# A change to a kernel

A Trainium2 kernel in Tile. Each change is traced through the code before it is run; then its result is given, and at the end why.

## The inputs

From the reference program:

~~~python
D_MODEL = 1024
BATCH = 1
SEQ = 128
DEPTH = 1
DEC_BATCH = 1
DEC_SEQ = 1024
PAST_LEN = 128
GRID_W = 64
MIX_WIDTH = D_MODEL
LRU_WIDTH = MIX_WIDTH // 2
LRU_BLOCKS = 8
LRU_BLOCK_W = LRU_WIDTH // LRU_BLOCKS
LRU_CONV_WIDTH = 4
LRU_CONV_PAD_LEFT = 2
LRU_C = 8.0
RET_WIDTH = MIX_WIDTH - LRU_WIDTH
RET_HEADS = 4
RET_HEAD_DIM = RET_WIDTH // RET_HEADS
RET_CHUNK = 128
IN_WIDTH = 2 * LRU_WIDTH + 4 * RET_WIDTH
FFN_HIDDEN = ((8 * D_MODEL // 3 + 127) // 128) * 128
FFN_CONV_WIDTH = 3
N_MOD = 6
EPS = 1e-6
kernel_name = 'hymba_rglru_retention_convffn_dit_step'
~~~

The reference program's inputs, by name, type and shape:

~~~text
x_prompt: float32 [1, 128, 1024]
x_sample: float32 [1, 1024, 1024]
state_lru_fw: float32 [1, 1, 512]
state_lru_bw: float32 [1, 1, 512]
state_ret_fw: float32 [1, 1, 4, 128, 128]
state_ret_bw: float32 [1, 1, 4, 128, 128]
c: float32 [1, 1024]
c_ctx: float32 [1024]
norm1_w: float32 [1, 1024]
w_mod: float32 [1, 1024, 6144]
b_mod: float32 [1, 6144]
w_in: float32 [1, 1024, 3072]
lru_conv_w: float32 [1, 4, 512]
lru_conv_b: float32 [1, 512]
lru_wa_fw: float32 [1, 8, 64, 64]
lru_ba_fw: float32 [1, 512]
lru_wx_fw: float32 [1, 8, 64, 64]
lru_bx_fw: float32 [1, 512]
lru_lambda_fw: float32 [1, 512]
lru_wa_bw: float32 [1, 8, 64, 64]
lru_ba_bw: float32 [1, 512]
lru_wx_bw: float32 [1, 8, 64, 64]
lru_bx_bw: float32 [1, 512]
lru_lambda_bw: float32 [1, 512]
ret_decay_fw: float32 [1, 4]
ret_decay_bw: float32 [1, 4]
ret_gn_w: float32 [1, 512]
w_out: float32 [1, 1024, 1024]
norm2_w: float32 [1, 1024]
ffn_w_gate: float32 [1, 1024, 2816]
ffn_w_up: float32 [1, 1024, 2816]
ffn_conv_w: float32 [1, 3, 3, 2816]
ffn_conv_b: float32 [1, 2816]
ffn_w_down: float32 [1, 2816, 1024]
final_norm_w: float32 [1024]
~~~

## The kernel

This version passes the check below. Parts that the changes do not touch are left out, as marked.

~~~python
import numpy as np
import concourse.bass as bass
import concourse.tile as tile
from concourse import mybir
F32 = mybir.dt.float32
F32R = mybir.dt.float32r
BF16 = mybir.dt.bfloat16
AF = mybir.ActivationFunctionType
ALU = mybir.AluOpType
MUL, ADD, SUB = ALU.mult, ALU.add, ALU.subtract
D = 1024
T = 1152
NB = 3
BW = 384
NT = 9
KD = 8
LW = 512
FH = 2816
NF = 22
# ... lines 20 to 26 stand in the diff
SEQ = ('c1 m0 p0 x0 h0 m1 x1 h1 m2 x2 w1 c0 m3 x3 m4 x4 w2 m5 x5 l0 m6 x6 w3 p1 m7 x7 | '
       'y0 s0 t1 y1 s1 t2 l1 y2 s2 t3 y3 s3 t4 y4 s4 t5 y5 s5 t6 y6 s6 t7 y7 s7 t8 t0')
WARM, NU, CD = 4, 14, 1
PIN0 = True
PIN1 = False
PINH = True
PINS = False
G0 = 0
ND = (0, 6)
CPIN = ()
M0 = 9
FB = (6, 0, 1)
EXTRA = ((4, 'l', 0), (20, 'g', 0))
PA, PB = (), ()
PINL = True
PRE = (10, 300, 100)
PM = [(m, k) for m in (1, 2, 3) for k in range(0, 8, 2)]
TORD = (1, 2, 3, 0, 4, 5, 6, 7, 8)
ORDER = ("R0 L0 R0 L0 R0 L0 R0 R0 R1 L1 L0 R1 R0 L1 L1 R1 R1 R1 R1 L2 "
         "R2 L1 R2 L2 R2 R3 L2 R2 R2 R2 R3 L3 R3 R3 L3 R3 L3 R3 L2 L3")
FIRST = (0, 12, 16, 8)
class Rot:
    def __init__(self, views):
        self.v, self.i = views, -1
    def __call__(self):
        self.i += 1
        return self.v[self.i % len(self.v)]
def body(tc, I, O):
    nc = tc.nc
    V, S, G, PE, Q = nc.vector, nc.scalar, nc.gpsimd, nc.tensor, nc.sync
    from contextlib import ExitStack
    ctx = ExitStack()
    with ctx:
        cp_ = ctx.enter_context(tc.tile_pool(name="cst", bufs=1))
        wp = ctx.enter_context(tc.tile_pool(name="wp", bufs=1))
        hp = ctx.enter_context(tc.tile_pool(name="hp", bufs=16))
        pp = ctx.enter_context(tc.tile_pool(name="pp", bufs=1, space=bass.MemoryType.PSUM))
        dp = ctx.enter_context(tc.tile_pool(name="dp", bufs=1, space=bass.MemoryType.DRAM))
        ps = pp.tile([128, 8, 512], F32, name="ps")
        ysc = dp.tile([NT, KD, 128, 128], F32, name="ysc")
        x2sc = dp.tile([NT, 128, D], F32, name="x2sc")
        rvec = dp.tile([2, 4, 128], F32, name="rvec")
        tvec = dp.tile([4, 256], F32, name="tvec")
        mrow = dp.tile([2, 2, D], F32, name="mrow")
        hsc = dp.tile([6, 128, D], F32, name="hsc")
        asc = dp.tile([NF, 128, T], F32, name="asc")
# ... lines 73 to 80 left out
        def wr():
            return wp.tile([128, 1024], F32, name="wr", tag="wr", bufs=4)
        def wh():
            return wp.tile([128, 1024], F32R, name="wh", tag="wh", bufs=3)
        def wl():
            return wp.tile([128, 1024], F32R, name="wl", tag="wl", bufs=3)
        def wg():
            return wp.tile([128, 1024], F32, name="wg", tag="g", bufs=2)
        def wt():
            return wp.tile([128, 1024], F32, name="wt", tag="wt", bufs=2)
        def ht_(n=U, dt=F32R, name="h", h0=0):
            return hp.tile([128, HW], dt, name=name, tag="h")[:, h0:h0 + n]
        pj = tc.tile_pool(name="pj", bufs=1)
        pq = pj.__enter__()
        def u_(name, n=U, dt=F32):
            return pq.tile([128, n], dt, name=name, tag="u", bufs=NU)
        def t_(name, n, bufs):
            return pq.tile([128, n], F32, name=name, tag=name, bufs=bufs)
        Ac1, Bc1, rcol, ecol, negsp, halfsp, mc = (
            t_(n, w, 1) for n, w in (("Ac1", 16), ("Bc1", 16), ("rcol", 28), ("ecol", 28), ("negsp", 8), ("halfsp", 8), ("mc", 64)))
        def pc(o, n=1):
            return par[:, o:o + n]
        hh = [ht_(U + 2, name="hh", h0=HW - U - 2) for _ in range(KD)]
        hl = [ht_(U + 2, name="hl", h0=HW - U - 2) for _ in range(KD)]
# ... lines 105 to 109 left out
        sbk = Rot([6, 7])
        def mm(out, l, r, start, stop):
            PE.matmul(out, l, r, start=start, stop=stop, skip_group_check=True)
        after, last_load = None, [None]
        def prep(src, n=1024, new=None):
            with tc.high_priority(offset=PREP):
                raw, h, l = (a()[:, :n] for a in new or (wr, wh, wl))
                with tc.issue_after(after) if after else ExitStack():
                    last_load[0] = Q.dma_start(raw, src)
                S.activation(h, raw, AF.Copy)
                G.tensor_tensor(l, raw, h.bitcast(F32), SUB)
            return h, l
        def cols(b, shift):
            return slice(b * BW, (b + 1) * BW) if not shift else slice(0 if b == 0 else 2 + b * BW, 2 + (b + 1) * BW)
        def gemm_T(b0, w, xh, xl, shift=False):
            h, l = (a.rearrange("p (k m) -> p k m", m=128) for a in w)
            nk = len(xh)
# ... lines 127 to 146 left out
        def y_load(k):
            xb[k] = t_(*YT[k])
            with order():
                return Q.dma_start(xb[k], I["xt"][k, :, :BW])
# ... lines 151 to 158 left out
        def tok_load(t):
            raw = wg()
# ... lines 161 to 173 left out
        for _ in range(WARM):
# ... lines 175 to 178 left out
        PREP = 0
# ... lines 180 to 194 left out
        def wl_load(i):
            raw = wr()
# ... lines 197 to 212 left out
        def decays():
            sm = t_("sf", 128, 1)
            lamdec = pc(P_LAM, 16)
            na, y, s, s2, p = (sm[:, 16 * i:16 * i + 16] for i in range(1, 6))
# ... lines 217 to 238 left out
        def mod_dot(dst, k, raw, rows, junk, pin=False, cs=(1, 0), pool=()):
# ... lines 240 to 253 left out
        def scale(k, c, pin=False):
# ... lines 255 to 257 left out
        def shift(k):
            mod_dot(Bc1, k, msh[k], crow, mj(), pool=(0,) if k in PB else ())
            sh, bm = cond(Bc1, k), pc(P_BM + 8 + k)
            S.activation(hh[k][:, 0:2], sh, AF.Identity, bias=bm)
            V.scalar_tensor_tensor(hl[k][:, 0:2], sh, bm, hh[k][:, 0:2].bitcast(F32), ADD, SUB)
        def modulate(k, c, src, lo, hi, pin=False):
# ... lines 264 to 269 left out
        def norm(blks, b):
            n = len(blks)
            t0, nt = 3 * blks[0], 3 * n
# ... lines 273 to 293 left out
        def m_finish(kind, c, dst, cs, pin=False):
# ... lines 295 to 303 left out
        def part(k, js, blks, bank, by_tile):
            prod = [(j, i, w, x) for j in js for i, (w, x) in enumerate(zip((0, 0, 1), (hh, hl, hh)))]
            prod = [p + (blk,) for p in (prod if by_tile else sorted(prod, key=lambda q: q[1])) for blk in blks]
# ... lines 307 to 319 left out
        for k in range(KD):
# ... lines 321 to 323 left out
            if k < KD - 1:
                wf_prep(k + 1)
            if k >= CD:
                scale(k - CD, 0, True)
            part(k, range(4), (1, 2), lambda j, blk: 2 * j + blk - 1, k == KD - 1)
        wx_prep(0)
        loads(seq[1])
        for k in range(KD - CD, KD):
            scale(k, 0)
        for j, kind in enumerate("xkvq"):
            early[FIRST[j]] = [u_(kind + "0") for _ in range(2 if kind == "x" else 1)]
        FK = tuple(zip(FIRST, "xkvq", (0,) * 4)) + EXTRA
        def raw_out(i, b):
            S.activation(early[i][-1][:, BW:].rearrange("p (b n) -> p b n", b=2), ps[:, b:b + 2, 2:BW + 2], AF.Copy)
        for j in range(4):
            raw_out(FIRST[j], 2 * j)
        for n, (i, kind, c) in enumerate(EXTRA):
            for k in range(KD):
# ... lines 342 to 351 left out
        for k in range(KD):
            part(k, range(6), (0,), lambda j, blk: B0[j], k == KD - 1)
# ... lines 354 to 356 left out
        def complete(j):
# ... lines 358 to 360 left out
            cs = m_const(i, kind, c, ps[:, b, 0:2])
            V.tensor_tensor(dst[-1][:, :BW], ps[:, b, 2:BW + 2], SS[:, :BW], MUL)
            V.tensor_tensor(dst[-1][:, BW:], dst[-1][:, BW:], SS[:, BW:], MUL)
            if i in FIRST:
                m_finish(kind, c, dst, cs)
            else:
                late[i] = (kind, c, dst, cs)
# ... lines 368 to 370 left out
        for _ in range(G0):
            gb()
        vec = t_("sf", 128, 1)[:, 0:16]
        V.tensor_scalar(vec[:, 0:4], rcol[:, 4:8], pc(P_DL), None, ADD)
# ... lines 375 to 377 left out
        b = sbk()
        PE.transpose(ps[0:16, b, 0:128], vec, ident)
        vrow = t_("so", 128, 1)
        V.tensor_copy(vrow[0:16, :], ps[0:16, b, 0:128])
        for i in range(2):
            Q.dma_start(tvec[:, i * 128:(i + 1) * 128], vrow[4 * i:4 * i + 4, :])
            Q.dma_start(rvec[i], vrow[8 + 4 * i:12 + 4 * i, :])
        def mtile(i, kind, c):
            if i in early:
                if i in late:
                    m_finish(*late[i], pin=PINL)
                return early[i]
            dst = [u_(kind) for _ in range(2 if kind == "x" else 1)]
            w = prep(I["win"][i])
            g = gb()
            gemm_T(g, w, hh, hl, True)
            cs = m_const(i, kind, c, ps[:, g, 0:2])
            V.tensor_tensor(b3(dst[-1]), ps[:, g:g + NB, 2:BW + 2], b3(SS), MUL)
            m_finish(kind, c, dst, cs)
            return dst
        def mod_bg(m, k, dst, rows, junk, raw, pin=False):
            with tc.issue_after(after) if after and m < 4 else ExitStack():
                Q.dma_start(raw, I["wm"][m, k])
            mod_dot(dst, k, raw, rows, junk, pin, pool=(0,) if (m, k) in PM else ())
        def mod_gate(g, grow):
# ... lines 403 to 409 stand in the diff
        todo = [(m, k) for m in (1, 2, 3) for k in range(KD)]
        def mod_step():
            if not todo:
                return
            m, k = todo.pop(0)
            with tc.high_priority(offset=PREP):
                mod_bg(m, k, (Bc2, Ac2, gcol)[m - 1], crow, mj(), wg(), True)
            if m == 1:
                V.tensor_scalar(cond(Bc2, k), cond(Bc2, k), pc(P_BM + 16 + k), None, ADD)
            elif m == 2:
                V.tensor_scalar(cond(Ac2, k), cond(Ac2, k), b1c[:, 8 + k:9 + k], pc(P_N2 + k), ADD, MUL)
        def lru(c):
            wgt = prep(I["wgate"][c], 512)
            xc, lx = mtile(c, "x", c)
            cw = [pc(P_CW + 4 * j + c) for j in range(4)]
            for j in (0, 1, 3):
                for lo, hi in ((0, 128), (128, T)):
                    s, e = (lo + 2 - j, hi) if j < 2 else (lo, hi - 1)
                    V.scalar_tensor_tensor(xc[:, s:e], lx[:, s + j - 2:e + j - 2], cw[j], xc[:, s:e], MUL, ADD)
            xh, xl = u_("xh", dt=F32R), u_("xl", dt=F32R)
            S.activation(xh, xc, AF.Copy)
            V.tensor_tensor(xl, xc, xh.bitcast(F32), SUB)
            yield
            gw = [a.rearrange("p (g m) -> p g m", m=128) for a in wgt]
            def gate(i, dst):
                g = gb()
                gemm_T(g, (gw[0][:, i, :], gw[1][:, i, :]), [xh], [xl])
                S.activation(b3(dst), psg(g), AF.Sigmoid, bias=pc(P_GB + 4 * i + c))
            bufs = []
            for d in range(2):
                bufs.append((u_("P"), u_("Q")))
                gate(2 * d, bufs[d][0])
                gate(2 * d + 1, bufs[d][1])
            yield
            for d in range(2):
                P, Qq = bufs[d]
                Tt = u_("T")
                ns, hs = negsp[:, 4 * d + c:4 * d + c + 1], halfsp[:, 4 * d + c:4 * d + c + 1]
                h0 = pc(P_H0 + 4 * d + c)
                S.activation(Tt, P, AF.Tanh, scale=hs)
                S.activation(P, P, AF.Exp, scale=ns)
                V.tensor_tensor(Qq, Qq, xc, MUL)
                V.scalar_tensor_tensor(Tt, P, 1.0, Tt, ADD, MUL)
                V.scalar_tensor_tensor(P, Tt, 2.0, Tt, SUB, MUL)
                S.activation(P, P, AF.Sqrt, scale=-1.0)
                V.tensor_scalar(Tt, Tt, -1.0, 1.0, MUL, ADD)
                V.tensor_tensor(Qq, Qq, P, MUL)
                if d == 0:
                    V.tensor_tensor_scan(P[:, 0:128], Tt[:, 0:128], Qq[:, 0:128], 0.0, MUL, ADD)
                    V.tensor_tensor_scan(P[:, 128:], Tt[:, 128:], Qq[:, 128:], h0, MUL, ADD)
                    V.tensor_copy(nlru[:, c:c + 1], P[:, 0:1])
                else:
                    V.tensor_tensor_scan(P[:, 0:128][:, ::-1], Tt[:, 0:128][:, ::-1], Qq[:, 0:128][:, ::-1],
                                         0.0, MUL, ADD)
                    V.tensor_tensor_scan(P[:, 128:][:, ::-1], Tt[:, 128:][:, ::-1], Qq[:, 128:][:, ::-1],
                                         h0, MUL, ADD)
                    V.tensor_copy(nlru[:, 4 + c:5 + c], P[:, 127:128])
            Pf, Pb = bufs[0][0], bufs[1][0]
            V.tensor_tensor(Pf, Pf, Pb, ADD)
# ... lines 469 to 471 left out
            Q.dma_start(ysc[:, 2 * c].rearrange("t p i -> p t i"), Pf.rearrange("p (t i) -> p t i", i=128))
            yield
        def ret(h):
# ... lines 475 to 479 left out
            msk = t_("msk", BW, 1)
            tv = tvec[h:h + 1, :]
            Q.dma_start(msk[:, 0:128], bass.AP(tensor=tv.tensor, offset=tv.offset, ap=[[1, 128], [1, 128]]))
            for i in range(2):
                Q.dma_start(msk[:, 128 * (i + 1):128 * (i + 2)], rvec[i, h:h + 1].to_broadcast([128, 128]))
# ... lines 485 to 533 left out
            for blk in range(3):
                b = sbk()
                for i in range(3):
                    t = 3 * blk + i
                    mm(ps[:, b, i * 128:(i + 1) * 128], tl(RK, t), tl(RQ, t), True, True)
                am, qf, qb = t_("am", BW, 1), t_("qf", BW, 1), t_("qb", BW, 1)
                r3 = lambda v: v.rearrange("p (c n) -> p c n", n=128)
                V.tensor_tensor(r3(am), r3(ps[:, b, 0:BW]), bc(mT[:, ::-1]), MUL)
                qs = RQ[:, blk * BW:(blk + 1) * BW]
                V.tensor_tensor(r3(qf), r3(qs), bc(hf), MUL)
                V.tensor_tensor(r3(qb), r3(qs), bc(hb), MUL)
                bo = sbk()
                for i in range(3):
                    t = 3 * blk + i
                    c = t - 1
                    o = ps[:, bo, i * 128:(i + 1) * 128]
                    mm(o, tl(am, i), tl(RVN, t), True, c < 0)
                    if c >= 0:
                        mm(o, tl(qb, i), SB[:, c], False, False)
                        mm(o, tl(qf, i), SF[:, c], False, True)
                on = t_("kb", BW, 2)
                bnst, bnag, gsc = t_("bnst", 18, 2), t_("bnag", 6, 2), t_("gsc", 8, 2)
                ag = bnag.rearrange("p (c n) -> p c n", n=2)
                for i in range(3):
                    st = bnst[:, 6 * i:6 * i + 6]
                    V.bn_stats(st, ps[:, bo, i * 128:(i + 1) * 128])
                    V.bn_aggr(bnag[:, 2 * i:2 * i + 2], st)
                var, rstd = gsc[:, 0:3], gsc[:, 3:6]
                V.tensor_scalar(var, ag[:, :, 1], EPS, None, ADD)
                G.tensor_tensor(rstd, var, mh[:, 0:3], ALU.pow)
                for i in range(3):
                    V.tensor_scalar(tl(on, i), ps[:, bo, i * 128:(i + 1) * 128], bnag[:, 2 * i:2 * i + 1],
                                    rstd[:, i:i + 1], SUB, MUL)
                b = sbk()
                for i in range(3):
                    PE.transpose(ps[:, b, i * 128:(i + 1) * 128], tl(on, i), ident)
                sl = slice(blk * BW, (blk + 1) * BW)
                V.scalar_tensor_tensor(RG[:, sl], ps[:, b, 0:BW], pc(P_GN + h), RG[:, sl], MUL, MUL)
                Q.dma_start(ysc[3 * blk:3 * blk + 3, 2 * h + 1].rearrange("t p i -> p t i"),
                            RG[:, sl].rearrange("p (t i) -> p t i", i=128))
            yield
        gens = {"LR"[i] + str(c): f(c) for c in range(4) for i, f in enumerate((lru, ret))}
        for i, g in enumerate(ORDER.split()):
            PREP = PRE[1] if i >= PRE[0] else PRE[2]
            next(gens[g])
# ... lines 579 to 581 left out
        Q.dma_start(O["nlru"], nlru)
        mod_gate(0, t_("so", 128, 1))
        g1 = [wg(), wg()]
        pj.__exit__(None, None, None)
        fpc = tc.tile_pool(name="fp", bufs=1)
        fp = fpc.__enter__()
        xb0 = [fp.tile([128, KD, BW], F32R, name="xb%d" % i) for i in range(2)]
        xq = {q: [fp.tile([128, 4, BW], F32R, name="x%s%d" % (q, i)) for i in range(2)] for q in ("11", "21", "22")}
        woh = [ht_(D, name="woh") for _ in range(KD)]
        wol = [ht_(D, name="wol") for _ in range(KD)]
        Y = {}
        def y_load(t, part):
            if part == 0:
                Y[t] = (wh(), wl())
            y, (h, l) = wr(), Y[t]
            sl = slice(0, 768) if part == 0 else slice(768, 1024)
            ks = slice(0, 6) if part == 0 else slice(6, 8)
            Q.dma_start(y[:, sl].rearrange("p (k i) -> p k i", i=128), ysc[t, ks].rearrange("k p i -> p k i"))
            S.activation(h[:, sl], y[:, sl], AF.Copy)
            V.tensor_tensor(l[:, sl], y[:, sl], h[:, sl].bitcast(F32), SUB)
        def wo_prep(k):
            raw = wr()
            Q.dma_start(raw, I["wout"][k])
            S.activation(woh[k], raw, AF.Copy)
            G.tensor_tensor(wol[k], raw, woh[k].bitcast(F32), SUB)
        def nat(pair, xh, xl, w_h, w_l, first, last, hs=(0, 1)):
            for h in hs:
                for i, (a, w) in enumerate(((xh, w_h), (xh, w_l), (xl, w_h))):
                    mm(ps[:, pair + h, :], a, w[:, h * 512:(h + 1) * 512], first and i == 0, last and i == 2)
        def y_mm(t, k, pair):
# ... lines 612 to 620 stand in the diff
                            g1[c].rearrange("p (h n) -> p h n", h=2), MUL)
            V.tensor_tensor(xv, xv, tm, ADD)
            Q.dma_start(x2sc[t], xv)
            ss, rs = stat[:, t:t + 1], stat[:, 16 + t:17 + t]
            S.activation(tm, xv, AF.Square, accum_out=ss)
            V.tensor_scalar(ss, ss, 1.0 / D, EPS, MUL, ADD)
            G.tensor_tensor(rs, ss, mh[:, 0:1], ALU.pow)
            V.tensor_scalar(tm, xv, rs, None, MUL)
            ht = fp.tile([128, KD, 128], F32, name="ht", tag="ht")
            for q in range(2):
                b = sbk()
                for i in range(4):
                    k = 4 * q + i
                    PE.transpose(ps[:, b, i * 128:(i + 1) * 128], tm[:, k * 128:(k + 1) * 128], ident)
                for i in range(4):
                    k = 4 * q + i
                    S.activation(ht[:, k], ps[:, b, i * 128:(i + 1) * 128], AF.Identity,
                                 bias=Bc2[:, 8 * c + k:8 * c + k + 1], scale=Ac2[:, 8 * c + k:8 * c + k + 1])
            sl = slice(t % 3 * 128, (t % 3 + 1) * 128)
            parts = {0: ((xb0, ht),), 1: ((xq["11"], ht[:, 0:4]), (xq["21"], ht[:, 4:8])), 2: ((xq["22"], ht[:, 4:8]),)}
# ... lines 641 to 649 stand in the diff
        for t in range(3):
            pairs[t] = pr()
            y_load(t, 0)
        for k in range(6):
            wo_prep(k)
            for t in range(3):
                y_mm(t, k, pairs[t])
        wo_prep(6)
        wo_prep(7)
        for t in range(3):
            y_load(t, 1)
            for k in (6, 7):
                y_mm(t, k, pairs[t])
# ... lines 663 to 834 stand in the diff
            part = stat[:, 30:32]
            xv = n_("xv", 3)
            Q.dma_start(xv, x2sc[t])
            dst = O["yp"] if t == 0 else O["ys"][(t - 1) * 128:t * 128]
            tm, sq = n_("tm", 3), n_("sq")
            w = D // halves
            for h in range(halves):
                sl = slice(h * w, (h + 1) * w)
                with tc.high_priority(offset=EV):
                    V.tensor_tensor(hv(tm[:, sl]), ps[:, pair + h * (halves - 1):pair + h + 3 - halves, :],
                                    hv(g2[0 if t == 0 else 1][:, sl]), MUL)
                    V.tensor_tensor(tm[:, sl], tm[:, sl], xv[:, sl], ADD)
                S.activation(sq[:, sl], tm[:, sl], AF.Square, scale=1.0 / 32,
                             accum_out=ss if halves == 1 else part[:, h:h + 1])
            if halves > 1:
                V.scalar_tensor_tensor(ss, part[:, 0:1], EPS, part[:, 1:2], ADD, ADD)
            else:
                V.tensor_scalar(ss, ss, EPS, None, ADD)
            G.tensor_tensor(rs, ss, mh[:, 0:1], ALU.pow)
            for h in range(halves):
# ... lines 855 to 876 stand in the diff
                        Q.dma_start(g2[c], mrow[1, c:c + 1].to_broadcast([128, D]))
# ... lines 878 to 884 stand in the diff
    col = lambda a, n: np.asarray(a).reshape(n, 128).T
    d = {}
    d["x"] = np.concatenate([f["x_prompt"][0], f["x_sample"][0]], 0)
    d["xt"] = d["x"].T.reshape(8, 128, T)
    par = np.zeros((128, NP), np.float32)
    def put(o, a):
        par[:, o:o + a.shape[1]] = a
    put(P_N1, col(f["norm1_w"][0], 8))
    put(P_N2, col(f["norm2_w"][0], 8))
    put(P_CW, col(f["lru_conv_w"][0], 16))
    put(P_CB, col(f["lru_conv_b"][0], 4))
    for i, n in enumerate(("lru_ba_fw", "lru_bx_fw", "lru_ba_bw", "lru_bx_bw")):
        put(P_GB + 4 * i, col(f[n][0], 4))
    for i, s in enumerate(("fw", "bw")):
        put(P_LAM + 4 * i, col(f["lru_lambda_" + s][0], 4))
        put(P_H0 + 4 * i, col(f["state_lru_" + s][0, 0], 4))
    put(P_LAM + 8, np.repeat(np.concatenate([f["ret_decay_fw"], f["ret_decay_bw"]], 1), 128, axis=0))
    put(P_GN, col(f["ret_gn_w"][0], 4))
    bm = f["b_mod"][0].reshape(6, D)
    for i, m in enumerate((1, 0, 3, 4)):
        put(P_BM + 8 * i, col(bm[m], 8))
    put(P_FW, f["ffn_conv_w"][0].reshape(9, NF, 128).transpose(2, 1, 0).reshape(128, 9 * NF))
    put(P_FB, col(f["ffn_conv_b"][0], NF))
# ... lines 908 to 911 left out
    for i, m in enumerate((2, 5)):
# ... lines 913 to 916 left out
    wm = f["w_mod"][0].reshape(D, 6, 8, 128).transpose(1, 2, 3, 0)
    d["wm"] = wm[[1, 3, 4, 2, 5]]
    d["wms"] = wm[0]
    d["crow"] = np.concatenate([f["c_ctx"], f["c"][0]]).reshape(1, 2 * D)
    d["win"] = f["w_in"][0].reshape(8, 128, 24, 128).transpose(2, 1, 0, 3).reshape(24, 128, 1024)
    d["wfirst"] = d["win"][list(FIRST)].reshape(4, 128, 4, 2, 128).transpose(2, 1, 3, 0, 4).reshape(4, 128, 1024)
    wg = np.zeros((4, 128, 4, 128), np.float32)
    for i, n in enumerate(("lru_wa_fw", "lru_wx_fw", "lru_wa_bw", "lru_wx_bw")):
        for b in range(8):
            s = 64 * (b % 2)
            wg[b // 2, s:s + 64, i, s:s + 64] = f[n][0, b]
    d["wgate"] = wg.reshape(4, 128, 512)
    d["sret"] = np.stack([f["state_ret_fw"][0, 0], f["state_ret_bw"][0, 0]])
    d["wout"] = f["w_out"][0].reshape(2, 4, 128, D).transpose(1, 0, 2, 3).reshape(8, 128, D)
    g, u = (f[n][0].reshape(8, 128, NF, 128).transpose(2, 1, 0, 3).reshape(NF, 128, 1024)
            for n in ("ffn_w_gate", "ffn_w_up"))
    d["wffn"] = np.stack([g, u], 1)
    d["wdown"] = f["ffn_w_down"][0].reshape(NF, 128, D)
    d["fnw"] = f["final_norm_w"].reshape(1, D)
    return {k: np.ascontiguousarray(v) for k, v in d.items()}
def kernel(**inputs):
# ... lines 938 to 941 left out
    I = {n: nc.dram_tensor("in_" + n, a.shape, mybir.dt.from_np(a.dtype), kind="ExternalInput").ap()
         for n, a in arrays.items()}
    O = {n: nc.dram_tensor("out_" + n, s, F32, kind="ExternalOutput").ap() for n, s in _OUTS.items()}
    with tile.TileContext(nc, schedule_with_timeline_sim=True) as tc:
        body(tc, I, O)
# ... lines 947 to 951 left out
~~~

## The check

Each version is built for the chip and then run in the instruction-level simulator with its race detector on. The run must end, and the outputs must be finite and agree with the reference within bounds. A version can fail by a data race, a semaphore race, a deadlock, NaN or inf, wrong values, a read of memory that it has not written, or a refusal by the build. The simulator fills memory that was never written with NaN and refuses most reads of bytes that still belong to an earlier tile. Tile gives a tile its slot at its first write; tiles of one tag take their slots in the order in which the code first writes them, while other ready work may be reordered; a deadlock over slots is found when the kernel is built.

## Change 1, to the kernel above

~~~diff
--- before.py
+++ after.py
@@ -20,7 +20,7 @@
 EPS = 1e-6
 U = T
 HW = U + 16
-FW, EV, FD = 200, 150, 100
+EV, AD, TP = 150, 4, 300
 P_N1, P_N2, P_CW, P_CB, P_GB, P_LAM, P_H0, P_GN = 0, 8, 16, 32, 36, 52, 385, 68
 P_BM, P_FW, P_FB, P_NE, P_DL, P_C, P_BG = 72, 104, 302, 324, 352, 353, 369
 NP = 393
@@ -403,7 +403,7 @@
             for c in range(2):
                 v = gcol[:, 8 * c:8 * c + 8]
                 V.tensor_tensor(v, v, pc(P_BG + 8 * g, 8), ADD)
-            b = sbk()
+            b = 3 if g else sbk()
             PE.transpose(ps[0:16, b, 0:128], gcol, ident)
             S.activation(grow[0:16, 0:128], ps[0:16, b, 0:128], AF.Copy)
             Q.dma_start(mrow[g].rearrange("c (k n) -> (c k) n", n=128), grow[0:16, 0:128])
@@ -612,9 +612,12 @@
             h, l = Y[t]
             sl = slice(k * 128, (k + 1) * 128)
             nat(pair, h[:, sl], l[:, sl], woh[k], wol[k], k == 0, k == KD - 1)
-        def post(t, pair):
+        def x_row(t):
             xv = wr()
             Q.dma_start(xv, I["x"][t * 128:(t + 1) * 128])
+            return xv
+        def post(t, pair):
+            xv = x_row(t)
             tm = wt()
             c = 0 if t == 0 else 1
             V.tensor_tensor(tm.rearrange("p (h n) -> p h n", h=2), ps[:, pair:pair + 2, :],
@@ -641,9 +644,10 @@
             for (xh, xl), src in parts[t // 3]:
                 V.tensor_copy(xh[:, :, sl], src)
                 V.tensor_tensor(xl[:, :, sl], src, xh[:, :, sl].bitcast(F32), SUB)
-            if t >= 3:
+            if 3 <= t < 8:
                 Q.dma_start(hsc[t - 3].rearrange("p (k i) -> p k i", i=128), ht)
-        pr = Rot([0, 2, 4])
+            return ht
+        pr = Rot([0, 2, 4, 0, 2, 4, 2, 4, 0])
         for c in range(2):
             Q.dma_start(g1[c], mrow[0, c:c + 1].to_broadcast([128, D]))
         pairs = {}
@@ -663,172 +667,281 @@
             post(t, pairs[t])
         WO = (3, 6, 4, 7, 5, 8)
         y_load(WO[0], 0)
-        for j, t in enumerate(WO):
+        for j, t in enumerate(WO[:-1]):
             p_ = pr()
-            if j + 1 < len(WO):
-                y_load(WO[j + 1], 0)
+            y_load(WO[j + 1], 0)
             y_load(t, 1)
             for k in range(KD):
                 y_mm(t, k, p_)
             post(t, p_)
+        p_ = pr()
+        y_load(8, 1)
+        gr, ga = [], [fp.tile([128, U], F32, name="ga")]
+        pu = fp.tile([128, BW + D], F32, name="pu")
+        bw = lambda v, j: v[:, j * BW:(j + 1) * BW]
+        X = {q: [[v[:, k] for k in range(4)] for v in xq[q]] for q in xq}
+        X0 = [[v[:, k] for k in range(KD)] for v in xb0]
+        psf = ps.rearrange("p b n -> p (b n)")
+        cvp = psf[:, 0:U]
+        reg = Rot([ps[:, b, 0:BW] for b in range(3, 8)])
+        rs3 = lambda v: v[:, 128:].rearrange("p (r c) -> p r c", c=64)
+        class Pinned:
+            def __init__(self, e):
+                self.e = e
+            def __getattr__(self, op):
+                f = getattr(self.e, op)
+                return lambda *a, **k: tc.keep_in_program_order(f(*a, **k))
+        v_, s_, g_, pe_ = (Pinned(e) for e in (V, S, G, PE))
+        v3 = lambda v: v.rearrange("p (k m) -> p k m", m=128)
+        def sw():
+            return (wp.tile([128, 1024], F32R, name="sh", tag="g", bufs=2),
+                    wp.tile([128, 1024], F32R, name="sl", tag="wt", bufs=2))
+        class Mat:
+            def __init__(self, p, m):
+                self.m, self.raw, self.w = m, [wr(), wr()], {}
+                for j in range(2):
+                    Q.dma_start(self.raw[j], I["wffn"][2 * p + j, m])
+            @property
+            def d(self):
+                return gr[2 * self.m:2 * self.m + 2]
+            def split(self, name, raw):
+                if name[0] == "n":
+                    h, l = wh(), wl()
+                else:
+                    h, l = sw()
+                for (o, i) in raw:
+                    s_.activation(h[:, o], i, AF.Copy)
+                for (o, i) in raw:
+                    g_.tensor_tensor(l[:, o], i, h[:, o].bitcast(F32), SUB)
+                f = [v3(v) for v in (h, l)]
+                a, b = ([v[:, 4 * j:4 * j + 4] for v in f] for j in range(2))
+                self.w.update({"n1": dict(n1=f, a11=a, a12=b), "n2": dict(n2=f, a22=b), "s12": dict(s1=a, s2=b),
+                               "s43": dict(s4=a, s3=b)}[name])
+            def n1(self):
+                self.split("n1", [(slice(0, 1024), self.raw[0])])
+            def n2(self):
+                self.split("n2", [(slice(0, 1024), self.raw[1])])
+            def sums(self, j, raw=None):
+                a11, a12, a21, a22 = (r[:, i * 512:(i + 1) * 512] for r in self.raw for i in range(2))
+                if j == 0:
+                    self.s = raw or fp.tile([128, D], F32, name="s12", tag="ht")
+                s1, s2 = self.s[:, :512], self.s[:, 512:]
+                for o, x, y, op in (((s1, a21, a22, ADD), (s2, s1, a11, SUB)), ((a11, a11, a21, SUB), (a12, a12, s2, SUB)))[j]:
+                    g_.tensor_tensor(o, x, y, op)
+            def s12(self):
+                self.split("s12", [(slice(0, 1024), self.s)])
+            def s43(self):
+                a = self.raw[0]
+                self.split("s43", [(slice(0, 512), a[:, 512:]), (slice(512, 1024), a[:, :512])])
+            def prod(self, o, w, x, first):
+                w = self.w[w]
+                nk = len(x[0])
+                for k in range(nk):
+                    for i, (a, b) in enumerate(((0, 0), (0, 1), (1, 0))):
+                        pe_.matmul(o, w[a][:, k, :], x[b][k], start=first and k == 0 and i == 0,
+                                   stop=k == nk - 1 and i == 2, skip_group_check=True)
+            def b0(self, j):
+                o = reg()
+                self.prod(o, "n%d" % (j + 1), X0, True)
+                s_.activation(bw(self.d[j], 0), o, AF.Copy)
+            def p1(self):
+                self.A = reg()
+                self.prod(self.A, "a11", X["11"], True)
+                self.p = tmp("p1")
+                s_.activation(self.p, self.A, AF.Copy)
+            def p2(self):
+                self.prod(self.A, "a12", X["21"], False)
+                s_.activation(bw(self.d[0], 1), self.A, AF.Copy)
+            def p6(self):
+                self.B = reg()
+                self.prod(self.B, "s2", X["t2"], True)
+                self.u = tmp("u6")
+                v_.tensor_tensor(self.u, self.p, self.B, ADD)
+            def p5(self):
+                self.C = reg()
+                self.prod(self.C, "s1", X["t1"], True)
+            def r5(self):
+                self.v = tmp("u5")
+                v_.tensor_tensor(self.v, self.p, self.C, ADD)
+            def p7(self):
+                self.prod(self.B, "s3", X["t3"], False)
+                v_.tensor_tensor(bw(self.d[1], 2), self.v, self.B, ADD)
+            def p3(self):
+                self.prod(self.C, "s4", X["22"], False)
+                v_.tensor_tensor(bw(self.d[0], 2), self.u, self.C, ADD)
+            def p4(self):
+                self.prod(self.B, "a22", X["t4"], False)
+                v_.tensor_tensor(bw(self.d[1], 1), self.p, self.B, ADD)
+        def tmp(name):
+            return bw(pu, ("p1", "u6", "u5").index(name))
+        class Conv:
+            def __init__(self, n):
+                self.n, self.g, self.u, self.o = n, gr[n % 2], gr[2 + n % 2], ga[n % 2]
+                self.j = iter([(j, c) for j in range(9) if j != 4 for c in range(1 + (j // 3 == 1))])
+            def center(self):
+                n = self.n
+                s_.activation(cvp, self.g, AF.Identity, bias=pc(P_FB + n), scale=pc(P_FW + 9 * n + 4))
+            def taps(self, n):
+                gs, cs, g = rs3(self.g), rs3(cvp), self.g
+                for j, c in [next(self.j) for _ in range(n)]:
+                    dr, dc = j // 3 - 1, j % 3 - 1
+                    wt_ = pc(P_FW + 9 * self.n + j)
+                    if c:
+                        o = cvp[:, max(0, -dc):128 - max(0, dc)]
+                        v_.scalar_tensor_tensor(o, g[:, max(0, dc):128 - max(0, -dc)], wt_, o, MUL, ADD)
+                        continue
+                    rl, rh, cl, ch = max(0, -dr), 16 - max(0, dr), max(0, -dc), 64 - max(0, dc)
+                    o = cs[:, rl:rh, cl:ch]
+                    v_.scalar_tensor_tensor(o, gs[:, rl + dr:rh + dr, cl + dc:ch + dc], wt_, o, MUL, ADD)
+            def gelu(self):
+                s_.activation(self.o, cvp, AF.Gelu_apprx_tanh)
+            def gated(self):
+                v_.tensor_tensor(self.o, self.o, self.u, MUL)
+                Q.dma_start(asc[self.n], self.o)
+        dw = []
+        def w_down():
+            raw = wr()
+            h, l = (wh(), wl()) if len(dw) % 5 < 3 else sw()
+            Q.dma_start(raw, I["wdown"][len(dw) % NF])
+            s_.activation(h, raw, AF.Copy)
+            g_.tensor_tensor(l, raw, h.bitcast(F32), SUB)
+            dw.append((h, l))
+        def a_prep(i):
+            a = at()
+            raw, h, l = (bw(a, j) for j in range(3))
+            Q.dma_start(raw.bitcast(F32), asc[i % NF][:, i // NF * BW:(i // NF + 1) * BW])
+            s_.activation(h, raw.bitcast(F32), AF.Copy)
+            v_.tensor_tensor(l, raw.bitcast(F32), h.bitcast(F32), SUB)
+            ah.append((h, l))
+        ah = []
+        class Down:
+            n1 = n2 = staticmethod(w_down)
+            def s43(self):
+                for i in range(AD):
+                    a_prep(i)
+                w_down()
+                w_down()
+            def __getattr__(self, a):
+                return lambda *x: None
+        def matrix(M, nx, cA, cB, m):
+            if m:
+                cA.center()
+            else:
+                cA.gated()
+                cB.taps(5)
+            nx.n1()
+            nx.sums(0)
+            M.b0(0)
+            if m:
+                cA.taps(5)
+            M.p1()
+            if not m:
+                cB.gelu()
+            M.p6()
+            if m:
+                cA.taps(5)
+            else:
+                cB.gated()
+            M.p5()
+            M.r5()
+            nx.s12()
+            if m:
+                cA.gelu()
+            M.p2()
+            if m:
+                cB.center()
+            nx.n2()
+            nx.sums(1)
+            M.p7()
+            if m:
+                cB.taps(4)
+            M.b0(1)
+            M.p3()
+            if m:
+                cB.taps(1)
+            nx.s43()
+            M.p4()
+        Ma = Mat(0, 0)
+        Ma.n1()
+        Ma.n2()
+        for k in range(KD):
+            y_mm(8, k, p_)
+        gr += [ht_(dt=F32, name="gr") for _ in range(3)]
         t123 = [[ht_(name="t") for _ in range(2)] for _ in range(4)]
         t4 = [ht_(name="t") for _ in range(3)]
-        gr = [ht_(dt=F32, name="gr") for _ in range(4)]
-        ga = [ht_(dt=F32, name="ga"), fp.tile([128, U], F32, name="ga")]
-        bw = lambda v, j: v[:, j * BW:(j + 1) * BW]
+        gr.insert(0, ht_(dt=F32, name="gr"))
+        ga.append(ht_(dt=F32, name="ga"))
         def xt(T, hl):
-            return [bw(t123[k][hl], T - 1) if T < 4 else bw(t4[(4 * hl + k) // 3], (4 * hl + k) % 3) for k in range(4)]
-        X = {q: [[v[:, k] for k in range(4)] for v in xq[q]] for q in xq}
+            return [bw(t123[k][hl], T - 1) if T < 4 else bw(t4[hl], k) if k < 3 else bw(t4[2], hl) for k in range(4)]
         X.update({"t%d" % T: [xt(T, hl) for hl in range(2)] for T in range(1, 5)})
-        X0 = [[v[:, k] for k in range(KD)] for v in xb0]
-        def t_build(i):
-            a, b = wg(), wg()
-            Q.dma_start(a, hsc[i])
-            Q.dma_start(b, hsc[3 + i])
+        def t_sum(i, a, b):
             a, b = (v.rearrange("p (k i) -> p k i", i=128) for v in (a, b))
-            tt = [wt().rearrange("p (k q i) -> p k q i", q=4, i=128) for _ in range(2)]
+            tt = [v[:, BW:].rearrange("p (k q i) -> p k q i", q=3, i=128) for v in gr[2:4]]
+            r4 = gr[1][:, BW:BW + 512].rearrange("p (k i) -> p k i", i=128)
             for j, t in enumerate(tt):
                 f, g = slice(2 * j, 2 * j + 2), slice(4 + 2 * j, 6 + 2 * j)
                 V.tensor_tensor(t[:, :, 0], b[:, f], a[:, f], SUB)
                 V.tensor_tensor(t[:, :, 1], b[:, g], t[:, :, 0], SUB)
                 V.tensor_tensor(t[:, :, 2], b[:, g], b[:, f], SUB)
-                V.tensor_tensor(t[:, :, 3], a[:, g], t[:, :, 1], SUB)
+                V.tensor_tensor(r4[:, f], a[:, g], t[:, :, 1], SUB)
+            return i, tt, r4
+        def t_split(i, tt, r4):
             sl = slice(i * 128, (i + 1) * 128)
             for k in range(4):
                 src = tt[k // 2][:, k % 2]
                 h, l = (v.rearrange("p (q n) -> p q n", n=BW)[:, :, sl] for v in t123[k])
-                S.activation(h, src[:, 0:3], AF.Copy)
-                V.tensor_tensor(l, src[:, 0:3], h.bitcast(F32), SUB)
-                h, l = X["t4"][0][k][:, sl], X["t4"][1][k][:, sl]
-                S.activation(h, src[:, 3], AF.Copy)
-                V.tensor_tensor(l, src[:, 3], h.bitcast(F32), SUB)
-        psf = ps.rearrange("p b n -> p (b n)")
-        cvp = psf[:, 0:U]
-        reg = Rot([psf[:, U:U + BW]] + [ps[:, b, 0:BW] for b in range(3, 8)])
-        rs3 = lambda v: v[:, 128:].rearrange("p (r c) -> p r c", c=64)
-        def ffn_w(src1, src2):
-            hi = tc.high_priority(offset=FW)
-            hi.__enter__()
-            raw = [wr(), wr()]
-            for r, s_ in zip(raw, (src1, src2)):
-                Q.dma_start(r, s_)
-            a11, a12, a21, a22 = (r[:, j * 512:(j + 1) * 512] for r in raw for j in range(2))
-            s12, s34 = wr(), wr()
-            G.tensor_tensor(s12[:, :512], a21, a22, ADD)
-            G.tensor_tensor(s12[:, 512:], s12[:, :512], a11, SUB)
-            G.tensor_tensor(s34[:, :512], a11, a21, SUB)
-            G.tensor_tensor(s34[:, 512:], a12, s12[:, 512:], SUB)
-            out = []
-            for n, r in enumerate((raw[0], s12, s34, raw[1])):
-                if n % 3 == 0:
-                    h, l = wh(), wl()
-                else:
-                    h = wp.tile([128, 1024], F32R, name="sh", tag="g", bufs=2)
-                    l = wp.tile([128, 1024], F32R, name="sl", tag="wt", bufs=2)
-                S.activation(h, r, AF.Copy)
-                G.tensor_tensor(l, r, h.bitcast(F32), SUB)
-                out.append([v.rearrange("p (k m) -> p k m", m=128) for v in (h, l)])
-            hi.__exit__(None, None, None)
-            n1, s12, s34, n2 = out
-            f = lambda w, j: [v[:, 4 * j:4 * j + 4] for v in w]
-            return dict(n1=n1, n2=n2, a11=f(n1, 0), a12=f(n1, 1), a22=f(n2, 1), s1=f(s12, 0), s2=f(s12, 1),
-                        s3=f(s34, 0), s4=f(s34, 1))
-        def prod(o, w, x, first):
-            nk = len(x[0])
-            for k in range(nk):
-                for i, (a, b) in enumerate(((0, 0), (0, 1), (1, 0))):
-                    mm(o, w[a][:, k, :], x[b][k], first and k == 0 and i == 0, k == nk - 1 and i == 2)
-        def tmp(name):
-            return fp.tile([128, BW], F32, name=name, tag=name)
-        class Pair:
-            def __init__(self, w, d):
-                self.w, self.d = w, d
-            def b0(self, j):
-                o = reg()
-                prod(o, self.w["n%d" % (j + 1)], X0, True)
-                S.activation(bw(self.d[j], 0), o, AF.Copy)
-            def p1(self):
-                self.A = reg()
-                prod(self.A, self.w["a11"], X["11"], True)
-                self.p = tmp("p1")
-                S.activation(self.p, self.A, AF.Copy)
-            def p2(self):
-                prod(self.A, self.w["a12"], X["21"], False)
-                S.activation(bw(self.d[0], 1), self.A, AF.Copy)
-            def p6(self):
-                self.B = reg()
-                prod(self.B, self.w["s2"], X["t2"], True)
-                self.u = tmp("u6")
-                with tc.high_priority(offset=EV):
-                    V.tensor_tensor(self.u, self.p, self.B, ADD)
-            def p5(self):
-                self.C = reg()
-                prod(self.C, self.w["s1"], X["t1"], True)
-                self.v = tmp("u5")
-                with tc.high_priority(offset=EV):
-                    V.tensor_tensor(self.v, self.p, self.C, ADD)
-            def p7(self):
-                prod(self.B, self.w["s3"], X["t3"], False)
-                with tc.high_priority(offset=EV):
-                    V.tensor_tensor(bw(self.d[1], 2), self.v, self.B, ADD)
-            def p4(self):
-                prod(self.B, self.w["a22"], X["t4"], False)
-                with tc.high_priority(offset=EV):
-                    V.tensor_tensor(bw(self.d[1], 1), self.p, self.B, ADD)
-            def p3(self):
-                prod(self.C, self.w["s4"], X["22"], False)
-                with tc.high_priority(offset=EV):
-                    V.tensor_tensor(bw(self.d[0], 2), self.u, self.C, ADD)
-            def run(self, steps):
-                for s_ in steps.split():
-                    if s_ in "01":
-                        self.b0(int(s_))
-                    else:
-                        getattr(self, s_)()
-        STEPS = "p1 p6 p5 0 p7 p2 1 p4 p3"
-        def conv(n, g):
-            S.activation(cvp, g, AF.Identity, bias=pc(P_FB + n), scale=pc(P_FW + 9 * n + 4))
-            gs, cs = rs3(g), rs3(cvp)
-            for j in range(9):
-                dr, dc = j // 3 - 1, j % 3 - 1
-                if dr == 0 and dc == 0:
-                    continue
-                wt_ = pc(P_FW + 9 * n + j)
-                rl, rh, cl, ch = max(0, -dr), 16 - max(0, dr), max(0, -dc), 64 - max(0, dc)
-                o = cs[:, rl:rh, cl:ch]
-                V.scalar_tensor_tensor(o, gs[:, rl + dr:rh + dr, cl + dc:ch + dc], wt_, o, MUL, ADD)
-                if dr == 0:
-                    o = cvp[:, max(0, -dc):128 - max(0, dc)]
-                    V.scalar_tensor_tensor(o, g[:, max(0, dc):128 - max(0, -dc)], wt_, o, MUL, ADD)
-            S.activation(ga[n % 2], cvp, AF.Gelu_apprx_tanh)
-        def gated(n, u):
-            V.tensor_tensor(ga[n % 2], ga[n % 2], u, MUL)
-            Q.dma_start(asc[n], ga[n % 2])
-        def ffn_pair(p, m):
-            return Pair(ffn_w(I["wffn"][2 * p, m], I["wffn"][2 * p + 1, m]), gr[2 * m:2 * m + 2])
-        for i in range(3):
-            t_build(i)
+                S.activation(h, src, AF.Copy)
+                V.tensor_tensor(l, src, h.bitcast(F32), SUB)
+            for v, ks in ((t4[0:2], slice(0, 3)), ((t4[2], t4[2][:, BW:]), slice(3, 4))):
+                h, l = (a[:, :(ks.stop - ks.start) * BW].rearrange("p (k n) -> p k n", n=BW)[:, :, sl] for a in v)
+                S.activation(h, r4[:, ks], AF.Copy)
+                V.tensor_tensor(l, r4[:, ks], h.bitcast(F32), SUB)
+        def h_load(t, v):
+            with tc.high_priority(offset=300):
+                Q.dma_start(v, hsc[t - 3])
+            return v
+        Ma.b0(0)
+        Ma.b0(1)
+        t0 = t_sum(0, h_load(3, ga[0][:, :D]), h_load(6, pu[:, BW:]))
+        ht8 = post(8, p_).rearrange("p k i -> p (k i)")
+        t_split(*t0)
+        h4, h7, h5 = h_load(4, wg()), h_load(7, wg()), h_load(5, ga[1][:, :D])
+        Mb = Mat(0, 1)
+        Mb.n1()
+        Ma.p1()
+        Ma.p2()
+        Mb.b0(0)
+        Mb.b0 = (lambda f: lambda j: f(j) if j else None)(Mb.b0)
+        Ma.sums(0, ga[0][:, :D])
+        t_split(*t_sum(1, h4, h7))
+        t_split(*t_sum(2, h5, ht8))
+        Ma.s12()
+        Ma.sums(1)
+        Ma.s43()
+        Ma.p6()
+        Ma.p5()
+        Ma.r5()
+        Mb.n2()
+        Ma.p7()
+        Mb.sums(0)
+        Mb.s12()
+        Mb.sums(1)
+        Ma.p3()
+        Mb.s43()
+        Ma.p4()
+        at = Rot([v for k in t123 for v in k] + t4)
         for p in range(NF // 2):
-            ffn_pair(p, 0).run(STEPS if p else "0 1 p1 p6 p5 p7 p2 p4 p3")
-            for j in range(2):
-                conv(2 * p + j, gr[j])
-            ffn_pair(p, 1).run(STEPS)
-            for j in range(2):
-                gated(2 * p + j, gr[2 + j])
+            cA, cB = Conv(2 * p), Conv(2 * p + 1)
+            Ma = Mat(p + 1, 0) if p + 1 < NF // 2 else Down()
+            matrix(Mb, Ma, cA, cB, 1)
+            if p + 1 < NF // 2:
+                Mb = Mat(p + 1, 1)
+                matrix(Ma, Mb, cA, cB, 0)
         fpc.__exit__(None, None, None)
         p2 = ctx.enter_context(tc.tile_pool(name="p2", bufs=1))
         n_ = lambda name, bufs=1, dt=F32: p2.tile([128, D], dt, name=name, tag=name, bufs=bufs)
         hv = lambda v: v.rearrange("p (h n) -> p h n", n=512)
-        def a_prep(n, g):
-            a = ht_(dt=F32R, name="a")
-            raw, h, l = (bw(a, j) for j in range(3))
-            with tc.high_priority(offset=FD):
-                Q.dma_start(raw.bitcast(F32), asc[n][:, g * BW:(g + 1) * BW])
-                S.activation(h, raw.bitcast(F32), AF.Copy)
-                V.tensor_tensor(l, raw.bitcast(F32), h.bitcast(F32), SUB)
-            return h, l
         crow = g2 = fnw = None
-        PREP = FD
         def out_tile(t, pair):
             halves = 2 if t == NT - 1 else 1
             ss, rs = stat[:, t:t + 1], stat[:, 16 + t:17 + t]
@@ -855,22 +968,35 @@
                 sl = slice(h * w, (h + 1) * w)
                 V.scalar_tensor_tensor(tm[:, sl], tm[:, sl], rs, fnw[:, sl], MUL, MUL)
                 Q.dma_start(dst[:, sl], tm[:, sl])
-        pd = Rot([0, 2, 4, 6])
+        cA.gated()
+        cB.taps(5)
+        pairs = ((6, 4, 0), (2, 6, 4), (0, 2, 6))
+        def d_mm(g, n, i):
+            h, l = (v[:, i * 128:(i + 1) * 128] for v in ah[g * NF + n])
+            nat(pairs[g][i], h, l, *dw[g * NF + n], n == 0, n == NF - 1)
         for g in range(3):
-            pairs = [pd() for _ in range(3)]
             for n in range(NF):
-                w = prep(I["wdown"][n])
-                ah, al = a_prep(n, g)
-                for i in range(3):
-                    sl = slice(i * 128, (i + 1) * 128)
-                    nat(pairs[i], ah[:, sl], al[:, sl], w[0], w[1], n == 0, n == NF - 1)
+                j = g * NF + n
+                if j + AD < 3 * NF:
+                    a_prep(j + AD)
+                if j not in (1, 2) and len(dw) < 3 * NF:
+                    w_down()
+                for i in range(2 if j < 3 else 3):
+                    d_mm(g, n, i)
+                if j == 2:
+                    cB.gelu()
+                    cB.gated()
+                    for m in range(3):
+                        d_mm(g, m, 2)
+                        if m < 2:
+                            w_down()
                 if g == 0 and n == 3:
                     crow = [n_("crow", 2) for c in range(2)]
                     for c in range(2):
                         crow_load(c)
                 if g == 0 and 4 <= n < 12:
                     mod_bg(4, n - 4, gcol, crow, n_("mj2", 1, BF16), n_("mw", 2))
-                if g == 0 and n == 12:
+                if g == 0 and n == 16:
                     mod_gate(1, n_("sq"))
                     g2 = [n_("g2", 2), n_("g2", 2)]
                     for c in range(2):
@@ -878,7 +1004,7 @@
                     fnw = n_("fnw")
                     Q.dma_start(fnw, I["fnw"].to_broadcast([128, D]))
             for i in range(3):
-                out_tile(3 * g + i, pairs[i])
+                out_tile(3 * g + i, pairs[g][i])
 _OUTS = {"yp": (128, D), "ys": (1024, D), "nlru": (128, 8), "nret_fw": (4, 128, 128), "nret_bw": (4, 128, 128)}
 def _pack(inputs):
     f = {k: np.asarray(v, dtype=np.asarray(v).dtype) for k, v in inputs.items()}
~~~

### Trace

1. Hunks, in order.
 - FW and FD go; EV stays 150, AD=4 and TP=300 are added.
 - `mod_gate` transposes into PSUM bank 3 when g=1.
 - `x_row` is split out; `post` now returns `ht` and stores `hsc` only for 3<=t<8.
 - `pr` becomes a list of nine pairs.
 - The WO loop loses its last tile, t=8, which is handled by hand.
 - The FFN is rewritten: `Mat`, `Conv`, `Down`, `matrix`; tags wr/wh/wl/g/wt/h/ht; `pu` and `ga[0]` in `fp`; `reg` over banks 3..7; `cvp` over banks 0..2.
 - The down projection is rewritten: `a_prep`, `w_down`, `d_mm`, fixed pairs.
 - `mod_gate(1)` moves from n=12 to n=16.

2. PSUM pairs. `pr` is called three times (0,2,4), five times (0,2,4,2,4), then once for t=8 (0). `Ma.b0` takes banks 3 and 4, and `post(8)` transposes in 6 and 7. `cvp` spans 1152 floats, which is banks 0, 1 and 128 columns of bank 2. Its first write is `cA.center()`, after `post(8)` has read banks 0 and 1. All are views of the one tile `ps`, so the accesses are ordered by its history.

3. Does a start flag clear an open group? The Trainium skill's PSUM page says a first matmul clears the whole bank on its quadrants. The prologue gives b0=3,4; A=5; Mb.b0(0)=6; B=7; C=3. Then Mb has A=4, B=5, C=6, b0(1)=7. The next matrix has b0(0)=3, A=4, B=5, C=6, b0(1)=7. Each matrix takes five regions from five banks, so A, B and C stay alone until p2, p4 and p3. No clearing happens inside a group.

4. The arithmetic. s1=a21+a22, s2=s1-a11, s3=a11-a21, s4=a12-s2. `s43` puts raw[:,512:] (s4) first and names `s4=a, s3=b`, which is right. B collects p6, p7, p4 and C collects p5, p3; u is taken after p6 and v after p5. The old order p6, p5, p7, p4, p3 read the same partial sums. `n1` reads raw[0] before `sums(1)` overwrites it.

5. T operands. `tt` uses gr[2], gr[3] from BW: 768 = 2*3*128. `r4` uses gr[1][:, 384:896]. `Ma.b0` wrote only columns 0:384 of gr[0] and gr[1], and Mb.b0(0) only 0:384 of gr[2]. `t_split` stores k=3 of T4 in t4[2] at 0 and at BW; `xt` reads `bw(t4[2], hl)`. They match. hsc: h3=0, h6=3, h4=1, h7=4, h5=2, and ht8 replaces index 5, which is no longer stored or read.

6. Tag h, 16 slots. woh and wol fill them until y_mm(8,7). Afterwards come four gr, eight t123, three t4 and one ga: 16. Every first write follows the t=8 matmuls, so no tile waits for a later one.

7. Tag wh, 3 slots: Y[8], Ma.n1, Ma.n2, then Mb.n1 takes Y[8]'s slot. Mb.n2 needs Ma.n1's, whose last users p1 and p2 stand earlier. In a middle trip nx.n1 has the third slot and nx.n2 follows M.p2. Tags g/wt: h4 and h7 are read before Ma.s12 and Ma.s43; nx.s12 follows p6 and p5, and nx.s43 follows p7 and p3. Tag ht: Mb.sums(0) follows `t_sum(2, h5, ht8)`, and Ma's sums live in ga[0] instead, after h3 was read.

8. Tag wr, 4 slots: y(8,1), Ma raw0, raw1, xv8. Mb's two take y's and xv8's slots, both finished by the end of `post(8)`. Mat(1,0) takes Ma's, after Ma.s43. This chain moves forward.

9. Last trip with `Down`: dw0 in n1, dw1 in n2 (Mb.n1's slot), four `a_prep`, dw2 and dw3. Index 2 gives 2%5<3, so dw2 wants wh, whose oldest holder is Mb.n2, still read by `M.p4()`, which comes after `nx.s43()`. Is this a cycle? p4 needs bank B after p7's evacuation, t4, and the weights; no ScalarE or GpSimd instruction behind dw2 feeds it. The preceding a_preps write t123[0] and t123[1], whose readers p5..p7 are done. With pins applied per engine, ScalarE waits for PE and PE proceeds. Only a pin across engines would close a cycle, and the printed lines do not show what `keep_in_program_order` spans.

10. Conv. The iterator holds six single taps plus 2*2, ten. cA takes 5+5; cB takes 4+1 then 5. cA.gelu precedes cB.center, and cB.gelu precedes the next cA.center. In the m=0 matrix, b0(0) writes gr[0] after cA has finished with it; gr[1] is written from b0(1) and p7 on, after cB's taps. gr[2] and gr[3] are read by gated before the next m=1 matrix.

11. After the loop: `fpc.__exit__` runs, then `cA.gated()` reads and writes ga[0], an `fp` tile. Do p2 tiles overwrite it first? The first p2 write is `crow` at n=3, later in the code than cA.gated and its store. Tile makes a tile's release depend on all its accessors, so crow should wait for the store. Whether an access after the pool's exit is refused is not printed. cB uses ga[1], in tag h, which stays open.

12. Down loop. a_prep(j+4) gives 66 in all; `at` has 11 tiles, so index j+4 replaces j-7, already consumed. dw: four, one at j=0, two inside j=2, then one each from j=3, reaching 66 at j=61. dw5 follows d_mm(0,0,2), dw6 follows d_mm(0,1,2), dw7 follows m=2, dw8 follows j=3's use of dw3, dw9 follows dw4's. All slots free in order. asc[20] and asc[21] are read at j=16 and 17, after both gated stores.

13. Banks there: g=0 uses (6,4,0). The pair at 0 waits until cB.gelu has read cvp, since j<3 issues only i=0,1. `mod_gate(1)` in bank 3 at n=16 meets nothing live; pair 2 starts in g=1. Tile 8 uses pair 6, and its halves read banks 6 and 7.

14. Space: fp is 24576+36864+4608+5632+4096=75776, hp 74752, wp 57344, together 207872 of about 212,800. The constants pool is partly left out; par is 1572 and ident 512, and the remaining visible columns are small. The old sum was 1024 lower. About 5,000 bytes remain for it, which looks enough, but the total cannot be formed.

15. Operands: GpSimd touches SBUF only; VectorE takes one PSUM tensor input per op, except the conv taps, which read `g` in SBUF and `o` in PSUM, still one. The slices that the new matmuls read lie in F32R tiles and are written as F32R.

16. Weighing: no wrong value or missing write follows. The remaining risks are ga[0] after the exit of its pool (held by the release over all accessors) and dw2 waiting for Mb.n2 (held by p4 being independent of ScalarE). The riskiest new access is `cA.gated()`; the order of its code before `crow` closes it. A pass is expected, with a build-time deadlock as the next likeliest result.

Verdict before the run: it passes the check (chance of passing: 68 in 100).

### Result

The version passed the check. It also gave the right result on a Trainium2 chip.

## Why change 1 passed

A near version deadlocked:

~~~text
DeadlockException: Deadlock detected!
Tile wh_8711 (needed by I-8714, InstActivation from kernel.py::693) is waiting for a slot of tag 'wh' (without tag= or offset=, a tile's tag is its name) of pool 'wp' (bufs=3); all of that tag's slots are held by wh_8494, wh_8589, wh_8690.
Tile wr_8838 (needed by I-8841, InstDMACopy from kernel.py::802) is waiting for a slot of tag 'wr' (without tag= or offset=, a tile's tag is its name) of pool 'wp' (bufs=4); all of that tag's slots are held by wr_8710, wr_8731, wr_8773, wr_8806.
[cut]
~~~

From that version to this one:

~~~diff
--- before.py
+++ after.py
@@ -694,4 +694,7 @@
         v_, s_, g_, pe_ = (Pinned(e) for e in (V, S, G, PE))
         v3 = lambda v: v.rearrange("p (k m) -> p k m", m=128)
+        def sw():
+            return (wp.tile([128, 1024], F32R, name="sh", tag="g", bufs=2),
+                    wp.tile([128, 1024], F32R, name="sl", tag="wt", bufs=2))
         class Mat:
             def __init__(self, p, m):
@@ -706,6 +709,5 @@
                     h, l = wh(), wl()
                 else:
-                    h = wp.tile([128, 1024], F32R, name="sh", tag="g", bufs=2)
-                    l = wp.tile([128, 1024], F32R, name="sl", tag="wt", bufs=2)
+                    h, l = sw()
                 for (o, i) in raw:
                     s_.activation(h[:, o], i, AF.Copy)
@@ -799,5 +801,6 @@
         dw = []
         def w_down():
-            raw, h, l = wr(), wh(), wl()
+            raw = wr()
+            h, l = (wh(), wl()) if len(dw) % 5 < 3 else sw()
             Q.dma_start(raw, I["wdown"][len(dw) % NF])
             s_.activation(h, raw, AF.Copy)
@@ -817,4 +820,6 @@
                 for i in range(AD):
                     a_prep(i)
+                w_down()
+                w_down()
             def __getattr__(self, a):
                 return lambda *x: None
@@ -975,5 +980,5 @@
                 if j + AD < 3 * NF:
                     a_prep(j + AD)
-                if len(dw) < 3 * NF:
+                if j not in (1, 2) and len(dw) < 3 * NF:
                     w_down()
                 for i in range(2 if j < 3 else 3):
@@ -984,4 +989,6 @@
                     for m in range(3):
                         d_mm(g, m, 2)
+                        if m < 2:
+                            w_down()
                 if g == 0 and n == 3:
                     crow = [n_("crow", 2) for c in range(2)]
~~~

The tightest place is the start of the down projection. For `j < 3` only two tiles are multiplied, because pair 0 lies in banks still holding `cvp`. So `d_mm(0, 0, 2)` must follow `cB.gelu()`, and the first weights stay live until then.

The near version took every weight from `wh`/`wl`, three slots, and called `w_down()` at j=0, 1 and 2. dw0, dw1 and dw2 filled the slots, and dw3 came at j=1. Its pinned ScalarE copy stands before the pinned `cB.gelu()`. The copy waits for dw0's release, that for `d_mm(0, 0, 2)`, and that for the gelu: a cycle.

The message fits. `wh_8711` is needed by an InstActivation from the `Pinned` line, three holders are listed, and `wr_8710`, numbered just before it, holds a `wr` slot. That the holders are dw0 to dw2 is likely; the message gives no indices.

Here `if len(dw) % 5 < 3 else sw()` gives dw3 and dw4 the `g`/`wt` slots, and `if j not in (1, 2)` stops further requests. dw5 and dw6 come only after `d_mm(g, m, 2)` for m=0 and 1, behind the gelu. The deciding rule, slots released only after all accessors plus a pinned engine order, comes from the code and the message.

The trace in hindsight. The forecast was right. Step 12 decided it: its placement of dw4 to dw9 recounts correctly, including `reaching 66 at j=61`, and step 13 adds that pair 0 waits for `cB.gelu`. Neither joins these with the pinned ScalarE order, and step 16 ranks `cA.gated()` and dw2 above this place, so the tightest risk was closed only in passing. Step 9 leaned on the unseen span of `keep_in_program_order`, step 11 on unseen handling of a tile used after its pool's exit, and step 14 on a partly hidden constants pool. The pass settles all three for this version: no cycle, no refusal, and the space fits. The near version's deadlock was found in the build, so nothing of it reached a chip.

To carry over. When weight preparation is pinned on an engine ahead of an evacuation and some matmuls are postponed behind that evacuation, count the weight tiles requested before it against the slots whose last reader comes before it.
